# A change to a kernel

A Trainium2 kernel in Tile. Each change is traced through the code before it is run; then its result is given, and at the end why.

## The inputs

From the reference program:

~~~python
D_MODEL = 2048
BATCH = 1
SEQ = 512
DEPTH = 2
MIX = D_MODEL
D_MLA = MIX // 2
D_CONV = MIX - D_MLA
N_HEADS = 8
NOPE_DIM = 128
ROPE_DIM = 64
V_DIM = D_MLA // N_HEADS
QK_DIM = NOPE_DIM + ROPE_DIM
Q_LORA = 512
KV_LORA = 256
ROPE_THETA = 10000.0
Q_BLOCK = 128
CONV_K = 31
IN_COLS = Q_LORA + KV_LORA + ROPE_DIM + D_MLA + 2 * D_CONV + D_CONV
EPS = 1e-6
kernel_name = "hybrid_mla_conformer_conv_headgroups"
_drawn_inputs = setup_inputs
def setup_inputs(seed: int = 0) -> dict:
    key = jax.random.key(seed)
    ks = jax.random.split(key, 24)
    f32 = jnp.float32
    def w(k, shape, fan_in):
        return jax.random.normal(k, shape, f32) * (fan_in ** -0.5)
    def gain(k, shape):
        return 1.0 + 0.05 * jax.random.normal(k, shape, f32)
    def small(k, shape):
        return 0.02 * jax.random.normal(k, shape, f32)
    x = jax.random.normal(ks[0], (BATCH, SEQ, D_MODEL), f32)
    c = jax.random.normal(ks[1], (BATCH, D_MODEL), f32)
    offsets = jax.random.randint(ks[2], (BATCH, 1), 0, 1024, dtype=jnp.int32)
    positions = offsets + jnp.arange(SEQ, dtype=jnp.int32)[None, :]
    return {
        'x': x,
        'c': c,
        'positions': positions,
        'ada_w': w(ks[3], (DEPTH, D_MODEL, 3 * D_MODEL), D_MODEL),
        'ada_b': small(ks[4], (DEPTH, 3 * D_MODEL)),
        'norm_g': gain(ks[5], (DEPTH, D_MODEL)),
        'w_in': w(ks[6], (DEPTH, D_MODEL, IN_COLS), D_MODEL),
        'q_lat_g': gain(ks[7], (DEPTH, Q_LORA)),
        'w_q_up': w(ks[8], (DEPTH, Q_LORA, N_HEADS * QK_DIM), Q_LORA),
        'kv_lat_g': gain(ks[9], (DEPTH, KV_LORA)),
        'w_kv_up': w(ks[10], (DEPTH, KV_LORA, N_HEADS * (NOPE_DIM + V_DIM)), KV_LORA),
        'q_norm_g': gain(ks[11], (DEPTH, QK_DIM)),
        'k_norm_g': gain(ks[12], (DEPTH, QK_DIM)),
        'glu_b': small(ks[13], (DEPTH, 2 * D_CONV)),
        'dw_w': w(ks[14], (DEPTH, CONV_K, D_CONV), CONV_K),
        'dw_b': small(ks[15], (DEPTH, D_CONV)),
        'conv_ln_g': gain(ks[16], (DEPTH, D_CONV)),
        'conv_ln_b': small(ks[17], (DEPTH, D_CONV)),
        'w_pw': w(ks[18], (DEPTH, D_CONV, D_CONV), D_CONV),
        'b_pw': small(ks[19], (DEPTH, D_CONV)),
        'w_out': w(ks[20], (DEPTH, MIX, D_MODEL), MIX),
    }
def setup_inputs(seed=0):
    import zlib
    import numpy as np
    out = dict(_drawn_inputs(seed))
    spreads = {}
    factors = {'ada_b': 3.003,
     'q_lat_g': 8.0,
     'kv_lat_g': 4.418,
     'q_norm_g': 8.0,
     'k_norm_g': 8.0,
     'glu_b': 8.0,
     'dw_b': 6.359,
     'conv_ln_g': 3.281,
     'conv_ln_b': 8.0,
     'b_pw': 6.014}
    for name, (base, spread) in spreads.items():
        noise = np.random.default_rng([zlib.crc32(name.encode()), seed]).standard_normal(out[name].shape)
        drawn = base * np.exp(spread * noise) if base else spread * noise
        out[name] = __import__('jax').numpy.asarray(drawn.astype(out[name].dtype))
    for name, factor in factors.items():
        out[name] = (out[name] * factor).astype(out[name].dtype)
    return out
~~~

## The kernel

This version passes the check below.

~~~python
import math
from contextlib import ExitStack
import concourse.bass as bass
import concourse.tile as tile
from concourse import mybir
from concourse.masks import make_identity
from concourse._compat import with_exitstack
F32 = mybir.dt.float32
F32R = mybir.dt.float32r
I32 = mybir.dt.int32
AF = mybir.ActivationFunctionType
ALU = mybir.AluOpType
AX = mybir.AxisListType
P = 128
S = 512
D = 2048
KC = D // P
NT = S // P
DEPTH = 2
H = 8
DC = 1024
NCC = DC // P
CK = 31
EPS = 1e-6
QKD = 192
SCALE = 1.0 / math.sqrt(QKD)
MASKV = -(2.0 ** 100)
TWO_PI = 2.0 * math.pi
C1 = 6.28125
C2 = float.fromhex("0x1.fb4p-10")
C3 = TWO_PI - C1 - C2
MAGIC = 12582912.0
RSCALE = -27.0 / 1024.0
VOFF = {}
_o = 0
NA = 64
for _n, _w in (("ada_b", 48), ("norm_g", 16), ("qlg", 4), ("kvlg", 2), ("qng", 1), ("kng", 1), ("krg", 1),
               ("krs", 1), ("qrg", 1), ("qrs", 1),
               ("glu_v", 8), ("glu_g", 8), ("dw_b", 8), ("lng", 8), ("lnb", 8), ("bpw", 8), ("dw", 8 * CK)):
    VOFF[_n] = _o
    _o += _w
NV = _o
@with_exitstack
def hybrid_trunk(ctx, tc, xT, c, pos, invf, vec, adaT, w_s, w_t, w_kr, w_q, w_kv, w_pw, w_o, outT):
    nc = tc.nc
    V, A, T = nc.vector, nc.scalar, nc.tensor
    cp = ctx.enter_context(tc.tile_pool(name="cp", bufs=1))
    lp = ctx.enter_context(tc.tile_pool(name="lp", bufs=2))
    wp = ctx.enter_context(tc.tile_pool(name="wp", bufs=2))
    big = ctx.enter_context(tc.tile_pool(name="big", bufs=22))
    mid = ctx.enter_context(tc.tile_pool(name="mid", bufs=1))
    pp = ctx.enter_context(tc.tile_pool(name="pp", bufs=2, space=bass.MemoryType.PSUM))
    dp = ctx.enter_context(tc.tile_pool(name="dp", bufs=1, space=bass.MemoryType.DRAM))
    x1d = dp.tile([KC, P, S], F32, tag="x1d", name="x1d")
    kfd = dp.tile([DEPTH * H, P, NT], F32, tag="kfd", name="kfd")
    cd = dp.tile([NCC // 2, P, 2, S], F32, tag="cd", name="cd")
    uid = [0]
    def nm(s):
        uid[0] += 1
        return f"{s}_{uid[0]}"
    def r4(n):
        return big.tile([P, 2, S], F32R, tag="r4", name=nm(n))
    def r4f(n):
        return big.tile([P, 2, S], F32, tag="r4", name=nm(n))
    def f2(n, tag="t", bufs=2, pool=None):
        if tag == "t":
            return tmp[0].tile([P, S], F32, tag=tag, bufs=tmp[1], name=nm(n))
        return (pool or mid).tile([P, S], F32, tag=tag, bufs=bufs, name=nm(n))
    tmp = [None, 0]
    def use_tmp(pool, bufs):
        tmp[0], tmp[1] = pool, bufs
    NM, NU = 13, 2
    WENG = SENG = nc.gpsimd
    AENG = V
    PENG = (nc.gpsimd, V)
    F0 = (3.25, 2, 2, 1, 0)
    F1 = (3.5, 2.75, 2.25, 1.75, 0)
    VBUD = 1.5
    GL = 2
    K1, KH = 3, 8
    EARLY, NI, MR0, MR = 1, 1, 0.6, 0.7
    GB, GC = 2, (0.8, 0.6, 13)
    ALL = ((0, 8), (8, 8))
    NB = {'mm': 2, 'up': 2, 's': 2, 'pz': 1, 'cv': 1}
    def psum(tag, n):
        return pp.tile([P, S], F32, tag=tag, bufs=NB[tag], name=nm(n))
    WT = ['mm', 'up', 'up']
    wtn = [0]
    def wpsum(n):
        wtn[0] += 1
        return psum(WT[wtn[0] % len(WT)], n)
    def f(ap):
        return ap.bitcast(F32)
    def ms(n):
        return f2(n, "m", NM)
    phase = ExitStack()
    sp = phase.enter_context(tc.tile_pool(name="sp", bufs=1))
    use_tmp(sp, 3)
    ident = cp.tile([P, P], F32, tag="ident", name="ident")
    make_identity(nc, ident)
    ones = cp.tile([P, P], F32, tag="ones", name="ones")
    V.memset(ones, 1.0)
    identr = cp.tile([P, P], F32R, tag="identr", name="identr")
    A.copy(out=identr, in_=ident)
    maskf = f2("maskf")[:, 0:P]
    V.memset(maskf, 0.0)
    nc.gpsimd.affine_select(out=maskf, in_=maskf, compare_op=ALU.is_ge, fill=MASKV, base=0,
                            pattern=[[-1, P]], channel_multiplier=1)
    maskr = cp.tile([P, P], F32R, tag="maskr", name="maskr")
    A.copy(out=maskr, in_=maskf)
    halves = cp.tile([P, 2], F32, tag="halves", name="halves")
    V.memset(halves, 0.0)
    V.memset(halves[0:64, 0:1], 1.0)
    V.memset(halves[64:128, 1:2], 1.0)
    cosT = cp.tile([P, S], F32, tag="cosT", name="cosT")
    sinT = cp.tile([P, S], F32, tag="sinT", name="sinT")
    def rope_tables():
        posi = sp.tile([P, S], I32, tag="t", bufs=3, name="posi")
        nc.sync.dma_start(out=posi, in_=pos.partition_broadcast(P))
        iv = cp.tile([P, 1], F32, tag="iv", name="iv")
        nc.sync.dma_start(out=iv, in_=invf)
        ang, rd = f2("ang"), f2("rd")
        V.tensor_copy(out=ang, in_=posi)
        V.tensor_scalar(out=ang, in0=ang, scalar1=iv, scalar2=None, op0=ALU.mult)
        V.tensor_scalar(out=rd, in0=ang, scalar1=1.0 / TWO_PI, scalar2=MAGIC, op0=ALU.mult, op1=ALU.add)
        V.tensor_scalar(out=rd, in0=rd, scalar1=MAGIC, scalar2=None, op0=ALU.subtract)
        for cc in (C1, C2, C3):
            V.scalar_tensor_tensor(out=ang, in0=rd, scalar=-cc, in1=ang, op0=ALU.mult, op1=ALU.add)
        V.tensor_scalar(out=ang, in0=ang, scalar1=3.1415925, scalar2=-3.1415925, op0=ALU.min, op1=ALU.max)
        A.activation(out=sinT, in_=ang, func=AF.Sin)
        for p0 in (0, 64):
            V.tensor_scalar(out=sinT[p0:p0 + 32], in0=sinT[p0:p0 + 32], scalar1=-1.0, scalar2=None, op0=ALU.mult)
        V.tensor_scalar(out=rd, in0=ang, scalar1=-1.0, scalar2=None, op0=ALU.mult)
        V.tensor_max(out=rd, in0=rd, in1=ang)
        V.tensor_scalar(out=rd, in0=rd, scalar1=-1.0, scalar2=math.pi / 2, op0=ALU.mult, op1=ALU.add)
        A.activation(out=cosT, in_=rd, func=AF.Sin)
    def rsqrt_small(x, y, t, scaled=True):
        V.tensor_scalar(out=y.bitcast(I32), in0=x.bitcast(I32), scalar1=-0.5, scalar2=1597463007.0,
                        op0=ALU.mult, op1=ALU.add)
        V.tensor_mul(out=t, in0=y, in1=x)
        V.tensor_mul(out=t, in0=t, in1=y)
        V.scalar_tensor_tensor(out=t, in0=t, scalar=-10.0 / 3.0, in1=t, op0=ALU.add, op1=ALU.mult)
        V.scalar_tensor_tensor(out=y, in0=t, scalar=5.0, in1=y, op0=ALU.add, op1=ALU.mult)
        V.tensor_mul(out=t, in0=y, in1=x)
        V.tensor_mul(out=t, in0=t, in1=y)
        V.scalar_tensor_tensor(out=y, in0=t, scalar=-64.0 / 3.0, in1=y, op0=ALU.add, op1=ALU.mult)
        if scaled:
            V.tensor_scalar(out=y, in0=y, scalar1=RSCALE, scalar2=None, op0=ALU.mult)
    def token_sums(sq, rhs=None):
        ps, nt = psum("pz", "st"), sq.shape[1] // P
        rhs = ones[0:sq.shape[0], 0:1] if rhs is None else rhs
        w = rhs.shape[1]
        for i in range(nt):
            T.matmul(out=ps[:, i * w:(i + 1) * w], lhsT=sq[:, i * P:(i + 1) * P], rhs=rhs, start=True, stop=True)
        return ps[:, 0:nt] if w == 1 else ps[:, 0:nt * w].rearrange("p (i w) -> p i w", w=w)
    bc_ins = [None, None]
    def token_bc(v, scale=1.0):
        nt = v.shape[1]
        dg = f2("dg")[:, 0:nt * P]
        dgv = dg.rearrange("p (i d) -> p i d", i=nt)
        bc_ins[0] = V.scalar_tensor_tensor(
            out=dgv, in0=ident.unsqueeze(1).to_broadcast([P, nt, P]), scalar=scale,
            in1=v.unsqueeze(2).to_broadcast([P, nt, P]), op0=ALU.mult, op1=ALU.mult)
        pb = psum("pz", "stb")[:, 0:nt * P]
        for i in range(nt):
            T.matmul(out=pb[:, i * P:(i + 1) * P], lhsT=ones, rhs=dgv[:, i], start=True, stop=True)
        return pb
    def token_rsqrt_bc(sqsum, n, out):
        sm = lp.tile([P, 3, sqsum.shape[1] // P], F32, tag="sm", name=nm("sm"))
        V.tensor_scalar(out=sm[:, 0], in0=token_sums(sqsum), scalar1=1.0 / n, scalar2=EPS, op0=ALU.mult, op1=ALU.add)
        rsqrt_small(sm[:, 0], sm[:, 1], sm[:, 2], False)
        pb = token_bc(sm[:, 1], RSCALE)
        A.copy(out=out, in_=pb)
        return pb
    def load_w(src, a, b):
        raw = wp.tile([P, 1024], F32, tag="raw", bufs=3, name=nm("raw"))
        rawv = raw[:, :a * b].rearrange("p (a b) -> p a b", a=a)
        nc.sync.dma_start(out=rawv, in_=src)
        return rawv
    def split_w(rawv, eng, pool=None):
        a, b = rawv.shape[1:]
        hi = wp.tile([P, 512], F32R, tag="hi", bufs=4, name=nm("hi"))
        lo = (pool or wp).tile([P, 512], F32R, tag="lo", bufs=1 if pool else 3, name=nm("lo"))
        hiv = hi[:, :a * b].rearrange("p (a b) -> p a b", a=a)
        lov = lo[:, :a * b].rearrange("p (a b) -> p a b", a=a)
        A.copy(out=hiv, in_=rawv)
        i = eng.tensor_tensor(out=lov, in0=rawv, in1=f(hiv), op=ALU.subtract)
        if eng is nc.gpsimd:
            tc.keep_in_program_order(i)
        return hiv, lov
    def mm3(ps, whi, wlo, mhi, mlo, start, stop):
        T.matmul(out=ps, lhsT=whi, rhs=mhi, start=start, stop=False)
        T.matmul(out=ps, lhsT=whi, rhs=mlo, start=False, stop=False)
        T.matmul(out=ps, lhsT=wlo, rhs=mhi, start=False, stop=stop)
    def wtile(ps, src, mov, spans, eng):
        for k0, nk in spans:
            raw = load_w(src[:, k0:k0 + nk, :], nk, P)
            for q in range(0, nk, 4):
                hi, lo = split_w(raw[:, q:q + 4], eng)
                for k in range(k0 + q, k0 + q + 4):
                    mm3(ps, hi[:, k - k0 - q], lo[:, k - k0 - q], mov[k][:, 0], mov[k][:, 1],
                        k == spans[0][0], k == sum(spans[-1]) - 1)
                yield
    bgq = []
    extra = [None]
    def bg(budget):
        while bgq and budget > 0:
            cost, fn = bgq.pop(0)
            fn()
            budget -= cost
    avec, lvec, mods = [], [None], []
    for l in range(DEPTH):
        t = lp.tile([P, NA], F32, tag="avec", name=nm("avec"))
        nc.sync.dma_start(out=t, in_=vec[l, :, 0:NA])
        avec.append(t)
        mods.append(lp.tile([P, 48], F32, tag="mod", name=nm("mod")))
    def vv(l, n, j=0, w=1):
        o = VOFF[n] + j
        return avec[l][:, o:o + w] if o < NA else lvec[0][:, o - NA:o - NA + w]
    class Gemv:
        def __init__(self, pool, bufs):
            self.pool, self.bufs = pool, bufs
            self.cb = pool.tile([P, D], F32, tag="cb", bufs=1, name=nm("cb"))
            row = pool.tile([P, D], F32, tag="ada", bufs=bufs, name=nm("crow"))[0:1]
            nc.sync.dma_start(out=row, in_=c.unsqueeze(0))
            for n in range(D // S):
                z = psum("s", "cb")
                T.matmul(out=z, lhsT=ones[0:1, :], rhs=row[:, n * S:(n + 1) * S], start=True, stop=True)
                A.activation(out=self.cb[:, n * S:(n + 1) * S], in_=z, func=AF.Silu)
        def block(self, l, b):
            t = self.pool.tile([P, D], F32, tag="ada", bufs=self.bufs, name=nm("ada"))
            nc.sync.dma_start(out=t, in_=adaT[l, b])
            V.tensor_tensor_reduce(out=t, in0=t, in1=self.cb, scale=1.0, scalar=vv(l, "ada_b", b),
                                   op0=ALU.mult, op1=ALU.add, accum_out=mods[l][:, b:b + 1])
    def shift(l, j):
        return mods[l][:, j:j + 1]
    def gs(l, j):
        return mods[l][:, 16 + j:17 + j]
    def gate(l, j):
        return mods[l][:, 32 + j:33 + j]
    def make_gs(l, j, w=1):
        sl = mods[l][:, 16 + j:16 + j + w]
        V.scalar_tensor_tensor(out=sl, in0=sl, scalar=1.0, in1=vv(l, "norm_g", j, w), op0=ALU.add, op1=ALU.mult)
    def make_h(l, j, x, rstd, h=None, tk=slice(0, S)):
        h = r4("h") if h is None else h
        hi, lo, x = h[:, 0, tk], h[:, 1, tk], x[:, tk]
        V.scalar_tensor_tensor(out=x, in0=x, scalar=gs(l, j), in1=rstd, op0=ALU.mult, op1=ALU.mult)
        A.activation(out=hi, in_=x, func=AF.Identity, bias=shift(l, j))
        bc_ins[1] = V.scalar_tensor_tensor(out=lo, in0=x, scalar=shift(l, j), in1=f(hi), op0=ALU.add,
                                           op1=ALU.subtract)
        return h
    HALF = [slice(0, S // 2), slice(S // 2, S)]
    def square_sum(acc, x, j):
        if j == 0:
            A.activation(out=acc, in_=x, func=AF.Square)
        else:
            sq = f2("sq")[:, 0:x.shape[1]]
            A.activation(out=sq, in_=x, func=AF.Square)
            V.tensor_add(out=acc, in0=acc, in1=sq)
    def first_x():
        xs = []
        acc, acc2 = ms("acc"), ms("acc2")
        for j in range(0, KC, 2):
            t = r4f("x")
            nc.sync.dma_start(out=t, in_=xT[j:j + 2].rearrange("k p t -> p k t"))
            for e in range(2):
                square_sum((acc, acc2)[e], t[:, e], j)
                xs.append(t[:, e])
        V.tensor_add(out=acc, in0=acc, in1=acc2)
        return xs, acc
    def layer(l, xs, rstd, rpsum):
        last = l == DEPTH - 1
        lvec[0] = lp.tile([P, NV - NA], F32, tag="lvec", bufs=1, name=nm("lvec"))
        nc.sync.dma_start(out=lvec[0], in_=vec[l, :, NA:NV])
        vt = lambda n, j=0, w=1: vv(l, n, j, w)
        tags = [t for t in ("up", "mm", "s", "cv", "pz") for _ in range(NB[t])]
        def chunk(tiles, src, hj, start, stop):
            raw = load_w(src, 8, P)
            for q in (0, 4):
                hi, lo = split_w(raw[:, q:q + 4], SENG)
                for n in range(4):
                    mm3(tiles[q + n], hi[:, n], lo[:, n], hj[:, 0], hj[:, 1], start, stop)
        def w_first(j):
            return w_s[l, j].rearrange("p (a b) -> p a b", a=8)
        h, part = [], [None] * H
        if l == 0:
            def modulated(j):
                if j >= EARLY:
                    scale0(j)
                g.block(0, j)
                h.append(make_h(0, j, xs[j], rstd if j else rpsum[0]))
            def park(tiles, where):
                for n in range(8):
                    p = where(n)
                    (A.copy if n % 2 else V.tensor_copy)(out=p, in_=tiles[n])
                    yield p
            def modulate_to(m):
                while len(h) < min(int(m), KC):
                    if len(h) < NI:
                        with tc.issue_after(rstd_ins.ins):
                            modulated(len(h))
                    else:
                        modulated(len(h))
            first = [psum(t, "z") for t in tags]
            for j in range(K1):
                modulate_to(j + 1)
                chunk(first, w_first(j), h[j], j == 0, j == K1 - 1)
            held = list(park(first, lambda n: ms("held") if n < 2 else f2("held", "held", 6, sp)))
            mg = [psum(t, "z") for t in tags]
            for j in range(KH):
                modulate_to(max(j + 1, K1 + MR0 * (j + 1)))
                chunk(mg, w_t[l, 0:H, :, j, :].rearrange("a p b -> p a b"), h[j], j == 0, j == KH - 1)
            part = list(park(mg, lambda n: ms("part")))
            first = [psum(t, "z") for t in tags]
            for j in range(K1, KC):
                modulate_to(max(j + 1, K1 + MR0 * KH + MR * (j + 1 - K1)))
                chunk(first, w_first(j), h[j], j == K1, j == KC - 1)
            for n in range(8):
                V.tensor_add(out=held[n], in0=first[n], in1=held[n])
                first[n] = held[n]
            rope_tables()
        else:
            ws = []
            for j in range(2):
                raw = load_w(w_first(j), 8, P)
                ws.append([split_w(raw[:, q:q + 4], SENG, extra[0] if j and q else None) for q in (0, 4)])
                h.append(r4("h"))
            first = [psum(t, "z") for t in tags[:7]]
            def early(n, tk):
                for j in range(2):
                    hi, lo = ws[j][n // 4]
                    mm3(first[n][:, tk], hi[:, n % 4], lo[:, n % 4], h[j][:, 0, tk], h[j][:, 1, tk], j == 0, False)
            for i, (tk, rs) in enumerate(zip(HALF, rpsum)):
                for j in range(2):
                    make_h(l, j, xs[j], rs if j == 0 else rstd[:, tk], h[j], tk)
                for j in range(2):
                    for n in range(7):
                        hi, lo = ws[j][n // 4]
                        mm3(first[n][:, tk], hi[:, n % 4], lo[:, n % 4], h[j][:, 0, tk], h[j][:, 1, tk], i == 0 and j == 0, False)
            first.append(psum(tags[7], "z"))
            early(7, slice(0, S))
            h_ins = bc_ins[1]
            for j in range(2, KC):
                h.append(make_h(l, j, xs[j], rstd))
                if todo:
                    with tc.issue_after(h_ins.ins):
                        gemv[0].block(*todo.pop(0))
                chunk(first, w_first(j), h[j], False, j == KC - 1)
        while last and todo:
            gemv[0].block(*todo.pop(0))
        sstat = lp.tile([P, 3, 2, NT], F32, tag="sstat", name=nm("sstat"))
        lat = []
        sacc = [ms("qss"), ms("kvss")]
        for n in range(6):
            z = first[n]
            gcol = vt("qlg", n) if n < 4 else vt("kvlg", n - 4)
            t = r4("lat")
            A.activation(out=t[:, 0], in_=z, func=AF.Copy, scale=gcol)
            V.scalar_tensor_tensor(out=t[:, 1], in0=z, scalar=gcol, in1=f(t[:, 0]), op0=ALU.mult, op1=ALU.subtract)
            square_sum(sacc[n // 4], z, n % 4)
            lat.append(t)
        lat_q, lat_kv = lat[:4], lat[4:]
        mout = [None] * H
        u_tiles = [None] * NCC
        glub = lp.tile([P, 8], F32, tag="glub", name=nm("glub"))
        V.tensor_scalar(out=glub, in0=vt("glu_g", 0, 8), scalar1=0.5, scalar2=None, op0=ALU.mult)
        def mg_tile(j):
            z = psum("mm", "mg")
            yield from wtile(z, w_t[l, j], h, ALL if part[j] is None else ((KH, KC - KH),), WENG)
            if part[j] is not None:
                V.tensor_add(out=part[j], in0=z, in1=part[j])
                z = part[j]
            m = part[j] if part[j] is not None else ms("mg")
            th = f2("mth")
            A.activation(out=th, in_=z, func=AF.Tanh, scale=0.5)
            V.scalar_tensor_tensor(out=m, in0=th, scalar=1.0, in1=z, op0=ALU.add, op1=ALU.mult)
            mout[j] = m
        def glu_gate(j, zg):
            while j - done[0] >= NU:
                bg(0.1)
            u = mid.tile([P, S + CK - 1], F32, tag="u", bufs=NU, name=nm("u"))
            V.memset(u[:, 0:CK - 1], 0.0)
            A.activation(out=u[:, CK - 1:], in_=zg, func=AF.Tanh, scale=0.5, bias=glub[:, j:j + 1])
            A.activation(out=u[:, CK - 1:], in_=u[:, CK - 1:], func=AF.Copy, scale=0.5, bias=0.5)
            u_tiles[j] = u
        def glu_val(j, zv):
            u = u_tiles[j]
            V.scalar_tensor_tensor(out=u[:, CK - 1:], in0=zv, scalar=vt("glu_v", j), in1=u[:, CK - 1:],
                                   op0=ALU.add, op1=ALU.mult)
        csum = ms("csum")
        done = [0]
        def conv_ops(j):
            u = u_tiles[j]
            box = []
            def tap(k):
                w = vt("dw", j * CK + k)
                if k == 0:
                    box.append(psum("cv", "cv"))
                    V.tensor_scalar(out=box[0], in0=u[:, 0:S], scalar1=w, scalar2=vt("dw_b", j),
                                    op0=ALU.mult, op1=ALU.add)
                else:
                    if k == CK - 1:
                        box.append(mid.tile([P, S], F32, tag="co", bufs=1, name=nm("co")))
                    V.scalar_tensor_tensor(out=box[-1], in0=u[:, k:k + S], scalar=w, in1=box[0],
                                           op0=ALU.mult, op1=ALU.add)
            def end():
                done[0] += 1
                o = box[1]
                nc.sync.dma_start(out=cd[j // 2, :, j % 2], in_=o)
                if j == 0:
                    A.copy(out=csum, in_=o)
                else:
                    V.tensor_add(out=csum, in0=csum, in1=o)
            bgq.extend((0.6, lambda k=k: tap(k)) for k in range(CK))
            bgq.append((0.6, end))
        def conv_tile(j):
            for fn, is_gate in ((glu_gate, 1), (glu_val, 0)):
                z = psum("mm", "z")
                yield from wtile(z, w_t[l, 8 + 2 * (j - 1) + is_gate], h, ALL, WENG)
                fn(j, z)
            conv_ops(j)
        def first_conv():
            glu_gate(0, first[7])
            glu_val(0, first[6])
            conv_ops(0)
        phase.close()
        ap = phase.enter_context(tc.tile_pool(name=f"ap{l}", bufs=1))
        use_tmp(ap, 3)
        def filler():
            for j in range(H):
                yield from mg_tile(j)
                if 2 <= j:
                    yield from conv_tile(j - 1)
            yield from conv_tile(7)
        filling = filler()
        due = [0]
        def fill(n):
            due[0] += n
            while due[0] >= 1:
                due[0] -= 1
                if next(filling, 0) is None:
                    bg(VBUD)
        FA, FB, FC, FD, FE = F0 if l == 0 else F1
        kz = psum("mm", "kz")
        for k0 in (0, 8):
            raw = load_w(w_kr[l, :, k0:k0 + 8, :], 8, 64)
            for q in (0, 4):
                cb = wp.tile([P, 4, P], F32R, tag="hi", bufs=4, name=nm("krw"))
                A.copy(out=cb[:, :, 0:64], in_=raw[:, q:q + 4])
                V.tensor_sub(out=cb[:, :, 64:128], in0=raw[:, q:q + 4], in1=f(cb[:, :, 0:64]))
                for k in range(4):
                    kk = k0 + q + k
                    if kk:
                        T.matmul(out=kz[0:64], lhsT=cb[:, k, 0:64], rhs=h[kk][:, 1], start=False, stop=False)
                    T.matmul(out=kz, lhsT=cb[:, k, :], rhs=h[kk][:, 0], start=kk == 0, stop=kk == KC - 1)
                    if kk == 0:
                        T.matmul(out=kz[0:64], lhsT=cb[:, k, 0:64], rhs=h[kk][:, 1], start=False, stop=False)
        k1, k2 = f2("k1"), f2("k2")
        A.copy(out=k2[0:64], in_=kz[64:128])
        V.tensor_add(out=k1[0:64], in0=kz[0:64], in1=k2[0:64])
        fill(GL)
        first_conv()
        fill(FA - GL)
        rlat = lp.tile([P, 2, NT], F32, tag="rlat", name=nm("rlat"))
        rlat2 = lp.tile([P, 2, NT], F32, tag="rlat2", name=nm("rlat2"))
        for q, n in ((0, 512), (1, 256)):
            V.tensor_scalar(out=sstat[:, 0, q], in0=token_sums(sacc[q]), scalar1=1.0 / n, scalar2=EPS,
                            op0=ALU.mult, op1=ALU.add)
        rsqrt_small(sstat[:, 0], rlat, sstat[:, 2])
        V.tensor_mul(out=rlat2, in0=rlat, in1=rlat)
        V.tensor_mul(out=sstat[:, 1, 1], in0=sstat[:, 0, 1], in1=rlat[:, 1])
        def rotate(x, n, g, gs, out):
            sw = f2("sw")
            for p0 in range(0, n, 64):
                A.copy(out=sw[p0:p0 + 32], in_=x[p0 + 32:p0 + 64])
                A.copy(out=sw[p0 + 32:p0 + 64], in_=x[p0:p0 + 32])
            V.scalar_tensor_tensor(out=out[0:n], in0=x[0:n], scalar=g[0:n], in1=cosT[0:n], op0=ALU.mult, op1=ALU.mult)
            V.scalar_tensor_tensor(out=sw[0:n], in0=sw[0:n], scalar=gs[0:n], in1=sinT[0:n], op0=ALU.mult, op1=ALU.mult)
            V.tensor_add(out=out[0:n], in0=out[0:n], in1=sw[0:n])
        krs = lp.tile([P, NT], F32, tag="krs", name=nm("krs"))
        RK = ap.tile([P, 2, S], F32R, tag="RK", name=nm("RK"))
        ksq = f2("ksq")
        A.activation(out=ksq[0:64], in_=k1[0:64], func=AF.Square)
        V.tensor_copy(out=krs, in_=token_sums(ksq[0:64]))
        kr = f2("kr", "pr", 2, ap)
        rotate(k1, 64, vt("krg"), vt("krs"), kr)
        V.tensor_mul(out=kr[0:64], in0=token_bc(sstat[:, 1, 1])[0:64], in1=kr[0:64])
        for p0 in (0, 64):
            A.copy(out=RK[p0:p0 + 64, 0], in_=kr[0:64])
            V.tensor_sub(out=RK[p0:p0 + 64, 1], in0=kr[0:64], in1=f(RK[0:64, 0]))
        def split_evac(z, g, tag, n):
            t = ap.tile([P, 2, S], F32R, tag=tag, bufs=2, name=nm(n))
            A.activation(out=t[:, 0], in_=z, func=AF.Copy, scale=g)
            V.scalar_tensor_tensor(out=t[:, 1], in0=z, scalar=g, in1=f(t[:, 0]), op0=ALU.mult, op1=ALU.subtract)
            return t
        pair = {}
        def rope_queries(p):
            raw = load_w(w_q[l, p, :, 8:12], 4, P)
            hi, lo = split_w(raw, AENG)
            z = psum("up", "qz")
            for k in range(4):
                mm3(z, hi[:, k], lo[:, k], lat_q[k][:, 0], lat_q[k][:, 1], k == 0, k == 3)
            sq = f2("rsq", "rsq", 1, ap)
            for e in range(2):
                A.activation(out=sq[64 - 64 * e:128 - 64 * e], in_=z[64 * e:64 * e + 64], func=AF.Square)
            qr = f2("qr")
            rotate(z, P, vt("qrg"), vt("qrs"), qr)
            R = []
            for e in range(2):
                r = ap.tile([P, S], F32R, tag="R", bufs=3, name=nm("R"))
                a, b = slice(64 * e, 64 * e + 64), slice(64 - 64 * e, 128 - 64 * e)
                A.copy(out=r[a], in_=qr[a])
                V.tensor_sub(out=r[b], in0=qr[a], in1=f(r[a]))
                R.append(r)
            return R, sq
        def up_head(hd):
            p, e = hd // 2, hd % 2
            if e == 0:
                pair["R"], pair["sq"] = rope_queries(p)
            F, G = f2("F"), f2("G")
            kp_, qp_ = slice(64 * e, 64 * e + 64), slice(64 - 64 * e, 128 - 64 * e)
            hi, lo = split_w(load_w(w_kv[l, p, :, 2 * e:2 * e + 2], 2, P), AENG)
            z = psum("up", "kz")
            for k in range(2):
                mm3(z, hi[:, k], lo[:, k], lat_kv[k][:, 0], lat_kv[k][:, 1], k == 0, k == 1)
            A.activation(out=F[kp_], in_=z[kp_], func=AF.Square)
            A.activation(out=G[kp_], in_=z[qp_], func=AF.Square)
            KT = split_evac(z, vt("kng"), "KT", "KT")
            hi, lo = split_w(load_w(w_q[l, p, :, 4 * e:4 * e + 4], 4, P), AENG)
            z = psum("up", "qz")
            for k in range(4):
                mm3(z, hi[:, k], lo[:, k], lat_q[k][:, 0], lat_q[k][:, 1], k == 0, k == 3)
            A.activation(out=F[qp_], in_=z[qp_], func=AF.Square)
            A.activation(out=G[qp_], in_=z[kp_], func=AF.Square)
            QT = split_evac(z, vt("qng"), "QT", "QT")
            V.tensor_add(out=F, in0=F, in1=G)
            V.tensor_add(out=F[qp_], in0=F[qp_], in1=pair["sq"][qp_])
            return KT, QT, pair["R"][e], F
        def factors(hd, st):
            e = hd % 2
            pst = lp.tile([P, 3, NT, 2], F32, tag="pst", name=nm("pst"))
            ms_, y, t = (pst[:, q] for q in range(3))
            b2 = lambda a: a.unsqueeze(2)
            V.tensor_mul(out=ms_[:, :, 0:1], in0=st[:, :, e:e + 1], in1=b2(rlat2[:, 1]))
            V.tensor_mul(out=ms_[:, :, 1:2], in0=st[:, :, 1 - e:2 - e], in1=b2(rlat2[:, 0]))
            V.tensor_add(out=ms_[:, :, 0:1], in0=ms_[:, :, 0:1], in1=b2(krs))
            V.tensor_scalar(out=ms_, in0=ms_, scalar1=1.0 / QKD, scalar2=EPS, op0=ALU.mult, op1=ALU.add)
            rsqrt_small(ms_, y, t)
            sc = lp.tile([P, NT], F32, tag="sc", name=nm("sc"))
            V.scalar_tensor_tensor(out=sc, in0=y[:, :, 1], scalar=SCALE, in1=rlat[:, 0], op0=ALU.mult, op1=ALU.mult)
            kft = lp.tile([P, NT], F32, tag="kft", name=nm("kft"))
            V.tensor_mul(out=kft, in0=y[:, :, 0], in1=rlat[:, 1])
            nc.sync.dma_start(out=kfd[l * H + hd], in_=kft)
            kf = ap.tile([P, S], F32, tag="kf", bufs=2, name=nm("kf"))
            nc.sync.dma_start(out=kf, in_=kfd[l * H + hd].rearrange("t i -> (t i)").partition_broadcast(P))
            return kf.rearrange("p (t i) -> p i t", i=NT), sc
        def up_values(p):
            raw = load_w(w_kv[l, p, :, 4:8], 4, P)
            hi, lo = split_w(raw, AENG)
            vt4 = [mid.tile([P, 2, 256], F32R, tag="m", bufs=NM, name=nm("v")) for _ in range(4)]
            vhv = [vt4[i // 2][:, i % 2] for i in range(NT)]
            vlv = [vt4[2 + i // 2][:, i % 2] for i in range(NT)]
            for i in range(NT):
                tk = slice(i * P, (i + 1) * P)
                z = psum("up", "vz")[:, 0:256]
                for k in range(2):
                    wh, wl = (a[:, 2 * k:2 * k + 2].rearrange("p e d -> p (e d)") for a in (hi, lo))
                    T.matmul(out=z, lhsT=lat_kv[k][:, 0, tk], rhs=wh, start=k == 0, stop=False)
                    T.matmul(out=z, lhsT=lat_kv[k][:, 1, tk], rhs=wh, start=False, stop=False)
                    T.matmul(out=z, lhsT=lat_kv[k][:, 0, tk], rhs=wl, start=False, stop=k == 1)
                A.activation(out=vhv[i], in_=z, func=AF.Copy, scale=rlat[:, 1, i:i + 1])
                V.scalar_tensor_tensor(out=vlv[i], in0=z, scalar=rlat[:, 1, i:i + 1], in1=f(vhv[i]),
                                       op0=ALU.mult, op1=ALU.subtract)
            return vhv, vlv
        def attend(e, KT, QT, R, kf, sc):
            pt = ap.tile([P, 2, 2, 5 * P], F32R, tag="pt", name=nm("pt"))
            sm = lp.tile([P, 4, NT], F32, tag="smx", name=nm("smx"))
            rh = slice(64 * e, 64 * e + 64)
            for i in range(NT):
                fill(FD)
                n = (i + 1) * P
                tk = slice(i * P, n)
                z = psum("s", "sc")
                T.matmul(out=z[:, :n], lhsT=QT[:, 0, tk], rhs=KT[:, 0, :n], start=True, stop=False)
                T.matmul(out=z[:, :n], lhsT=QT[:, 1, tk], rhs=KT[:, 0, :n], start=False, stop=False)
                T.matmul(out=z[:, :n], lhsT=QT[:, 0, tk], rhs=KT[:, 1, :n], start=False, stop=False)
                T.matmul(out=z[:, tk], lhsT=identr, rhs=maskr, start=False, stop=False)
                T.matmul(out=z[:, :n], lhsT=R[:, tk], rhs=RK[:, 0, :n], start=False, stop=False)
                T.matmul(out=z[:, :n], lhsT=R[rh, tk], rhs=RK[rh, 1, :n], start=False, stop=True)
                mx, nb, sums, rec = (sm[:, q, i:i + 1] for q in range(4))
                scl = sc[:, i:i + 1]
                pr = f2("pr", "pr", 2, ap)
                V.tensor_tensor_reduce(out=pr[:, :n].rearrange("p (i t) -> p i t", t=P),
                                       in0=z[:, :n].rearrange("p (i t) -> p i t", t=P), in1=kf[:, :i + 1], scale=1.0, scalar=-3.4e38,
                                       op0=ALU.mult, op1=ALU.max, accum_out=mx)
                V.tensor_scalar(out=nb, in0=mx, scalar1=scl, scalar2=-1.0, op0=ALU.mult, op1=ALU.mult)
                A.activation(out=pr[:, :n], in_=pr[:, :n], func=AF.Exp, scale=scl, bias=nb, accum_out=sums)
                V.reciprocal(out=rec, in_=sums)
                V.tensor_scalar(out=pr[:, :n], in0=pr[:, :n], scalar1=rec, scalar2=None, op0=ALU.mult)
                z2 = psum("pz", "pz")
                order = {0: [0], 1: [0, 1], 2: [0, 1, 2], 3: [0, 1, 3, 2]}[i]
                for s_, b in enumerate(order):
                    T.transpose(out=z2[:, s_ * P:(s_ + 1) * P], in_=pr[:, b * P:(b + 1) * P], identity=ident)
                z2v = z2.rearrange("p (b q) -> p b q", b=NT)
                def evac(s0, ns, dsts):
                    A.copy(out=dsts(0), in_=z2v[:, s0:s0 + ns])
                    V.tensor_sub(out=dsts(1), in0=z2v[:, s0:s0 + ns], in1=f(dsts(0)))
                if i == 0:
                    evac(0, 1, lambda q: pt[:, q, 0:1, 0:P])
                else:
                    flat = lambda q: pt[:, q].rearrange("p r c -> p (r c)")
                    o0, o1 = i * P, 640 + (i - 1) * P
                    evac(0, 2, lambda q: pair_ap(flat(q), o0, o1 - o0))
                    if i == 2:
                        evac(2, 1, lambda q: pt[:, q, 1:2, 3 * P:4 * P])
                    if i == 3:
                        evac(2, 2, lambda q: pair_ap(flat(q), 4 * P, 640))
            return pt
        def values(hd, pt, vhv, vlv):
            e = hd % 2
            z = psum("up", "pv")
            for b in range(NT):
                mov = {0: (0, 0), 1: (1, 0), 2: (1, 3 * P), 3: (0, 4 * P)}[b]
                nq = (NT - b) * P
                o = z[:, b * P:S]
                ph = pt[:, 0, mov[0], mov[1]:mov[1] + nq]
                pl = pt[:, 1, mov[0], mov[1]:mov[1] + nq]
                es = slice(e * P, (e + 1) * P)
                T.matmul(out=o, lhsT=vhv[b][:, es], rhs=ph, start=b == 0, stop=False)
                T.matmul(out=o, lhsT=vhv[b][:, es], rhs=pl, start=False, stop=False)
                T.matmul(out=o, lhsT=vlv[b][:, es], rhs=ph, start=False, stop=b == NT - 1)
            m = mout[hd]
            V.scalar_tensor_tensor(out=m, in0=z, scalar=0.5, in1=m, op0=ALU.mult, op1=ALU.mult)
        def pair_ap(flat, off, step):
            a = flat[:, off:off + P]
            return bass.AP(a.tensor, a.offset, [list(a.ap[0]), [step, 2], [1, P]])
        cur = up_head(0)
        fill(FA)
        fac = factors(0, token_sums(cur[3], halves))
        for hd in range(H):
            if hd % 2 == 0:
                vv_ = up_values(hd // 2)
            fill(FB)
            if hd < H - 1:
                nxt = up_head(hd + 1)
            fill(FC)
            if hd < H - 1:
                nfac = factors(hd + 1, token_sums(nxt[3], halves))
            pt = attend(hd % 2, *cur[:3], *fac)
            values(hd, pt, *vv_)
            fill(FE)
            cur, fac = nxt, nfac
        fill(100)
        phase.close()
        bp = phase.enter_context(tc.tile_pool(name=f"bp{l}", bufs=1))
        use_tmp(bp, 2)
        mean, vacc, crs = ms("mean"), ms("vacc"), ms("crs")
        ctile = []
        def ln_mean():
            V.tensor_scalar(out=csum, in0=csum, scalar1=1.0 / DC, scalar2=None, op0=ALU.mult)
            pm = psum("pz", "pm")
            T.matmul(out=pm, lhsT=ones, rhs=csum, start=True, stop=True)
            A.copy(out=mean, in_=pm)
        def ln_center(j):
            if j % 2 == 0:
                t = bp.tile([P, 2, S], F32, tag="c", bufs=4, name=nm("c"))
                nc.sync.dma_start(out=t, in_=cd[j // 2])
                ctile.extend((t[:, 0], t[:, 1]))
            V.tensor_sub(out=ctile[j], in0=ctile[j], in1=mean)
            square_sum(vacc, ctile[j], j)
        def ln_silu(j):
            V.tensor_mul(out=ctile[j], in0=ctile[j], in1=crs)
            A.activation(out=ctile[j], in_=ctile[j], func=AF.Silu, scale=vt("lng", j), bias=vt("lnb", j))
        bgq.append((2.0, ln_mean))
        for j in range(NCC):
            bgq.append((1.2, lambda j=j: ln_center(j)))
        bgq.append((3.0, lambda: token_rsqrt_bc(vacc, DC, crs)))
        for j in range(NCC):
            bgq.append((0.8, lambda j=j: ln_silu(j)))
        if not last:
            gemv.append(Gemv(bp, GB))
        def more(n):
            owed[0] += 0 if last else n
            while owed[0] > 0.999 and len(todo) > KC:
                gemv[0].block(*todo.pop(0))
                owed[0] -= 1
        cg = []
        for j in range(NCC):
            more(GC[0])
            z = wpsum("cg")
            for _ in wtile(z, w_t[l, 22 + j], h, ALL, WENG):
                bg(VBUD)
            if j % 2 == 0:
                t = r4f("cg")
            A.activation(out=t[:, j % 2], in_=z, func=AF.Silu)
            cg.append(t[:, j % 2])
        bg(1e9)
        u2 = []
        for j in range(NCC):
            t = r4("u2")
            A.copy(out=t[:, 0], in_=ctile[j])
            V.tensor_sub(out=t[:, 1], in0=ctile[j], in1=f(t[:, 0]))
            u2.append(t)
        def cat_split(src):
            t = r4("cat")
            A.copy(out=t[:, 0], in_=src)
            V.tensor_sub(out=t[:, 1], in0=src, in1=f(t[:, 0]))
            return t
        ccat = []
        for j in range(NCC):
            more(GC[1])
            z = wpsum("pw")
            for _ in wtile(z, w_pw[l, j], u2, ((0, 8),), PENG[l]):
                pass
            y = f2("y")
            V.scalar_tensor_tensor(out=y, in0=z, scalar=vt("bpw", j), in1=cg[j], op0=ALU.add, op1=ALU.mult)
            ccat.append(cat_split(y))
        cat = [cat_split(mout[j]) for j in range(H)] + ccat
        nxs = []
        nacc = None if last else ms("nacc")
        rate = (len(todo) - KC - owed[0] + 0.5) / GC[2]
        for j in range(KC):
            more(rate)
            z = wpsum("wo")
            xr = f2("xr", "xr", 2, bp)
            nc.sync.dma_start(out=xr, in_=xT[j] if l == 0 else x1d[j])
            if j == KC - 1:
                t = xr if last else ms("x1")
                ws = [(k0 + q, split_w(raw[:, q:q + 4], V, bp if k0 == 0 and q else None)) for k0 in (8, 0)
                      for raw in (load_w(w_o[l, j][:, k0:k0 + 8, :], 8, P),) for q in (0, 4)]
                rstd, rpsum = None if last else ms("rstd"), []
                for tk in HALF:
                    if tk.start:
                        z = psum("s", "wo")
                    for i, (k0, (hi, lo)) in enumerate(ws):
                        for k in range(4):
                            mm3(z[:, tk], hi[:, k], lo[:, k], cat[k0 + k][:, 0, tk], cat[k0 + k][:, 1, tk],
                                i == 0 and k == 0, i == 3 and k == 3)
                    V.scalar_tensor_tensor(out=t[:, tk], in0=z[:, tk], scalar=gate(l, j), in1=xr[:, tk],
                                           op0=ALU.mult, op1=ALU.add)
                    nc.sync.dma_start(out=(outT if last else x1d)[j][:, tk], in_=t[:, tk])
                    if not last:
                        square_sum(nacc[:, tk], t[:, tk], j)
                        rpsum.append(token_rsqrt_bc(nacc[:, tk], D, rstd[:, tk]))
                if not last:
                    nxs.append(t)
                    extra[0] = bp
                break
            for _ in wtile(z, w_o[l, j], cat, ((8, 8), (0, 8)), PENG[l]):
                pass
            if last:
                t = xr
            elif j < 12:
                if j % 2 == 0:
                    tp = r4f("x1")
                t = tp[:, j % 2]
            else:
                t = ms("x1")
            V.scalar_tensor_tensor(out=t, in0=z, scalar=gate(l, j), in1=xr, op0=ALU.mult, op1=ALU.add)
            nc.sync.dma_start(out=outT[j] if last else x1d[j], in_=t)
            if not last:
                nxs.append(t)
                square_sum(nacc, t, j)
        assert last or len(todo) == KC
        if not last:
            make_gs(l + 1, 0, 16)
        return (nxs, rstd, rpsum) if not last else None
    g = Gemv(sp, 3)
    todo = [(0, 32 + j) for j in range(KC)] + [(1, j) for j in range(48)]
    gemv, owed = [], [0]
    xs, acc = first_x()
    def scale0(j):
        g.block(0, 16 + j)
        make_gs(0, j)
    for j in range(EARLY):
        scale0(j)
    rstd0 = ms("rstd")
    state = (xs, rstd0, [token_rsqrt_bc(acc, D, rstd0)])
    rstd_ins = bc_ins[0]
    for l in range(DEPTH):
        state = layer(l, *state)
    phase.close()
_INS = ["xT", "c", "pos", "invf", "vec", "adaT", "w_s", "w_t", "w_kr", "w_q", "w_kv", "w_pw", "w_o"]
def layout(x, c, positions, ada_w, ada_b, norm_g, w_in, q_lat_g, w_q_up, kv_lat_g, w_kv_up, q_norm_g, k_norm_g,
           glu_b, dw_w, dw_b, conv_ln_g, conv_ln_b, w_pw, b_pw, w_out):
    import numpy as np
    L = DEPTH
    a = {}
    a["xT"] = x[0].T.reshape(KC, P, S)
    a["c"] = c[0]
    a["pos"] = positions[0]
    invf = (1.0 / (np.float32(10000.0) ** (np.arange(0, 64, 2, dtype=np.float32) / np.float32(64)))).astype(np.float32)
    a["invf"] = np.tile(invf, 4).reshape(P, 1)
    col = lambda v: v.reshape(L, -1, P).transpose(0, 2, 1)
    kr, qr = k_norm_g[:, P:], q_norm_g[:, P:]
    dup = lambda v: np.concatenate([v, v], axis=1)
    swap = lambda v: np.concatenate([v[:, 32:], v[:, :32]], axis=1)
    a["vec"] = np.concatenate([
        col(ada_b), col(norm_g), col(q_lat_g), col(kv_lat_g), col(q_norm_g[:, :P]), col(k_norm_g[:, :P]), col(dup(kr)),
        col(dup(swap(kr))), col(dup(qr)), col(dup(swap(qr))),
        col(glu_b[:, :DC]), col(glu_b[:, DC:]), col(dw_b), col(conv_ln_g), col(conv_ln_b), col(b_pw),
        dw_w.reshape(L, CK, NCC, P).transpose(0, 3, 2, 1).reshape(L, P, NCC * CK)], axis=2)
    a["adaT"] = ada_w.transpose(0, 2, 1).reshape(L, 48, P, D)
    q, kv, kr, mg, val, gt, cgt = np.split(w_in, [512, 768, 832, 1856, 2880, 3904], axis=2)
    rows = lambda w: w.reshape(L, -1, P, w.shape[2])
    a["w_s"] = np.concatenate([rows(q), rows(kv), rows(val)[..., :P], rows(gt)[..., :P]], axis=3)
    tiles = lambda w: w.reshape(L, -1, P, w.shape[2] // P, P).transpose(0, 3, 2, 1, 4)
    vg = np.stack([tiles(val), tiles(gt)], axis=2).reshape(L, 16, P, KC, P)
    a["w_t"] = np.concatenate([tiles(mg), vg[:, 2:], tiles(cgt)], axis=1)
    a["w_kr"] = rows(kr).transpose(0, 2, 1, 3)
    w = w_q_up.reshape(L, 4, P, 4, 2, QKD).transpose(0, 3, 2, 4, 1, 5)
    rope = w[..., P:].transpose(0, 1, 2, 4, 3, 5).reshape(L, 4, P, 1, 4, P)
    a["w_q"] = np.concatenate([w[..., :P], rope], axis=3).reshape(L, 4, P, 12, P)
    w = w_kv_up.reshape(L, 2, P, 4, 2, 2, P)
    kv_k, kv_v = w[..., 0, :].transpose(0, 3, 2, 4, 1, 5), w[..., 1, :].transpose(0, 3, 2, 1, 4, 5)
    a["w_kv"] = np.concatenate([kv_k, kv_v], axis=3).reshape(L, 4, P, 8, P)
    a["w_pw"] = tiles(w_pw)
    a["w_o"] = tiles(w_out)
    return {n: np.ascontiguousarray(a[n]) for n in _INS}
def kernel(**inputs):
    import numpy as np
    import concourse.bacc as bacc
    from concourse.bass_utils import run_bass_kernel_spmd
    nc = bacc.Bacc("TRN2", target_bir_lowering=False, num_devices=1)
    lay = layout(**{k: np.asarray(v) for k, v in inputs.items()})
    arrays, args = {}, []
    for n in _INS:
        arrays[f"in_{n}_dram"] = lay[n]
        args.append(nc.dram_tensor(f"in_{n}_dram", lay[n].shape, mybir.dt.from_np(lay[n].dtype), kind="ExternalInput").ap())
    out = nc.dram_tensor("out_0_dram", (KC, P, S), F32, kind="ExternalOutput").ap()
    with tile.TileContext(nc) as tc:
        hybrid_trunk(tc, *args, out)
    r = run_bass_kernel_spmd(nc, [arrays], core_ids=[0])
    got = r.results[0]["out_0_dram"]
    return np.ascontiguousarray(got.reshape(D, S).T).reshape(1, S, D)
~~~

## The check

Each version is built for the chip and then run in the instruction-level simulator with its race detector on. The run must end, and the outputs must be finite and agree with the reference within bounds. A version can fail by a data race, a semaphore race, a deadlock, NaN or inf, wrong values, a read of memory that it has not written, or a refusal by the build. The simulator fills memory that was never written with NaN and refuses most reads of bytes that still belong to an earlier tile. Tile gives a tile its slot at its first write; tiles of one tag take their slots in the order in which the code first writes them, while other ready work may be reordered; a deadlock over slots is found when the kernel is built.

## Change 1, to the kernel above

~~~diff
--- before.py
+++ after.py
@@ -478,7 +478,11 @@
             V.scalar_tensor_tensor(out=sw[0:n], in0=sw[0:n], scalar=gs[0:n], in1=sinT[0:n], op0=ALU.mult, op1=ALU.mult)
             V.tensor_add(out=out[0:n], in0=out[0:n], in1=sw[0:n])
         krs = lp.tile([P, NT], F32, tag="krs", name=nm("krs"))
-        RK = ap.tile([P, 2, S], F32R, tag="RK", name=nm("RK"))
+        RK = ap.tile([P, 3, S], F32R, tag="RK", name=nm("RK"))
+        zero = f2("zero")
+        V.memset(zero, 0.0)
+        A.copy(out=RK[64:128, 1], in_=zero[64:128])
+        A.copy(out=RK[0:64, 2], in_=zero[0:64])
         ksq = f2("ksq")
         A.activation(out=ksq[0:64], in_=k1[0:64], func=AF.Square)
         V.tensor_copy(out=krs, in_=token_sums(ksq[0:64]))
@@ -487,7 +491,7 @@
         V.tensor_mul(out=kr[0:64], in0=token_bc(sstat[:, 1, 1])[0:64], in1=kr[0:64])
         for p0 in (0, 64):
             A.copy(out=RK[p0:p0 + 64, 0], in_=kr[0:64])
-            V.tensor_sub(out=RK[p0:p0 + 64, 1], in0=kr[0:64], in1=f(RK[0:64, 0]))
+            V.tensor_sub(out=RK[p0:p0 + 64, 1 + p0 // 64], in0=kr[0:64], in1=f(RK[0:64, 0]))
         def split_evac(z, g, tag, n):
             t = ap.tile([P, 2, S], F32R, tag=tag, bufs=2, name=nm(n))
             A.activation(out=t[:, 0], in_=z, func=AF.Copy, scale=g)
@@ -575,7 +579,6 @@
         def attend(e, KT, QT, R, kf, sc):
             pt = ap.tile([P, 2, 2, 5 * P], F32R, tag="pt", name=nm("pt"))
             sm = lp.tile([P, 4, NT], F32, tag="smx", name=nm("smx"))
-            rh = slice(64 * e, 64 * e + 64)
             for i in range(NT):
                 fill(FD)
                 n = (i + 1) * P
@@ -586,7 +589,7 @@
                 T.matmul(out=z[:, :n], lhsT=QT[:, 0, tk], rhs=KT[:, 1, :n], start=False, stop=False)
                 T.matmul(out=z[:, tk], lhsT=identr, rhs=maskr, start=False, stop=False)
                 T.matmul(out=z[:, :n], lhsT=R[:, tk], rhs=RK[:, 0, :n], start=False, stop=False)
-                T.matmul(out=z[:, :n], lhsT=R[rh, tk], rhs=RK[rh, 1, :n], start=False, stop=True)
+                T.matmul(out=z[:, :n], lhsT=R[:, tk], rhs=RK[:, 1 + e, :n], start=False, stop=True)
                 mx, nb, sums, rec = (sm[:, q, i:i + 1] for q in range(4))
                 scl = sc[:, i:i + 1]
                 pr = f2("pr", "pr", 2, ap)
@@ -821,7 +824,7 @@
     import numpy as np
     import concourse.bacc as bacc
     from concourse.bass_utils import run_bass_kernel_spmd
-    nc = bacc.Bacc("TRN2", target_bir_lowering=False, num_devices=1)
+    nc = bacc.Bacc("TRN2", target_bir_lowering=False, num_devices=1, dynamic_dma_scratch_size=1024)
     lay = layout(**{k: np.asarray(v) for k, v in inputs.items()})
     arrays, args = {}, []
     for n in _INS:
~~~

### Trace

1. The hunks, in order.
 - `RK` in pool `ap` (tag RK, bufs=1) grows from `[P, 2, S]` to `[P, 3, S]`. A new `zero = f2("zero")` takes a slot of tag `t` in `ap` (bufs=3). A memset fills it, and two ScalarE copies write `RK[64:128, 1]` and `RK[0:64, 2]`.
 - The subtract in the `p0` loop now writes plane `1 + p0 // 64`.
 - `rh` is removed.
 - The last score matmul uses `R[:, tk]` and `RK[:, 1 + e, :n]`, with 128 contraction rows instead of 64. It writes PSUM tag `s`, as before.
 - `Bacc` gets `dynamic_dma_scratch_size=1024`.

2. Who writes each part of `RK`?
 - Plane 0: `A.copy(out=RK[p0:p0 + 64, 0], in_=kr[0:64])` at p0=0 and p0=64 fills rows 0-63 and 64-127.
 - Plane 1: the subtract at p0=0 has index 1+0=1 and fills rows 0-63. The zero copy fills rows 64-127.
 - Plane 2: the subtract at p0=64 has index 1+1=2 and fills rows 64-127. The zero copy fills rows 0-63.
 All six half-planes are written once, over all 512 columns. Nothing unwritten is left for a matmul to read, and no two writers overlap.

3. Do the halves line up with `R`? In `rope_queries`, `a` is rows 64e to 64e+63 and holds the rounded query. `b` is the other half and holds the remainder.
 - e=0: R rows 0-63 are hi and rows 64-127 are lo. `RK[:, 1]` is k_lo on rows 0-63 and zero on 64-127. The product is q_hi·k_lo + q_lo·0.
 - e=1: hi is on rows 64-127. `RK[:, 2]` has k_lo on rows 64-127 and zero on 0-63. The product is again q_hi·k_lo.
 The old line computed the same sum from `R[rh, tk]` and `RK[rh, 1, :n]`. The extra terms are finite values times 0, because both halves of every `R` tile are written before `R.append(r)`. Heads 0, 3 and 7 pass hd % 2 = 0, 1 and 1, so plane 1 or 2 is picked to match `pair["R"][e]`.

4. Is the remainder right in both planes? `V.tensor_sub(... in0=kr[0:64], in1=f(RK[0:64, 0]))` reads plane 0 rows 0-63, which were written at p0=0 before either subtract. At p0=64 its output starts at partition 64 while both inputs start at partition 0. The two SBUF inputs share a start quadrant, so the VectorE hang rule in the Trainium skill's VectorE page (two SBUF inputs in different quadrants) does not apply.

5. Are the new operands legal?
 - `V.memset(zero, 0.0)` writes an F32 SBUF tile of 128 partitions.
 - `A.copy` reads F32 at partitions 64 and 0 and writes F32R at the same partitions. It is the same rounding copy form that makes `identr` and `maskr`, so the matmul operand comes from an instruction writing F32R.
 - The matmul has lhsT [128,128], rhs [128,n] with n = 128, 256, 384, 512, and out z[:, :n]. At n=512 that is 2048 bytes, one bank. Both operands start at partition 0.
 Legal in each case.

6. Does the accumulation group still hold? The first matmul has start=True on `z[:, :n]` and the later ones start=False. The last has stop=True over the same columns and all 128 output partitions. The changed matmul alters contraction rows only, so the bank bits behave as before. It also no longer switches to a half-height row group at base 64. No PSUM tile was added.

7. Can `zero` jam tag `t`, which has three slots? Just before it, `k2` was last read by the add into `k1`. In layer 0 `fill(FA - GL)` writes one `mth` tile, and it is read by the gate multiply that follows it. `k1` is held until `rotate`. So `k1` takes one slot and `zero` takes another.
 Its two readers need only the fresh `RK` slot of the pool opened this layer. The last reader stands before `ksq` is first written. `ksq` then needs one slot, and later `sw` and `dg` one each, while `k1` holds one. No first write waits on a reader placed behind it. In layer 1 the pool `ap1` is new and the same count holds.

8. Is the memset-to-copy order across VectorE and ScalarE covered? Both name the tile `zero`, and Tile records the write then the read. Slot reuse by a later tile of tag `t` waits on the release after both copies. `RK` readers in `attend` on TensorE depend on both the copies and the subtracts through the same tile. Covered.

9. Space in the `ap` phase, in bytes per partition.
 - cp: four 512-byte tiles, cosT and sinT 4096, halves and iv 64 padded: 6208.
 - lp: sm 128, avec 512, mod 384, lvec 308·4=1232 padded to 1248, sstat 192, glub 64, rlat 64, rlat2 64, krs 64, pst 192, sc 64, kft 64, smx 128: 3168.
 - wp: 12288 + 8192 + 6144 = 26624.
 - big: 22·4096 = 90112.
 - mid: 26624 + 2·2176 + 2048 = 33024.
 Base: 159136.
 ap before: t 6144, RK 4096, pr 4096, KT 8192, QT 8192, rsq 2048, R 6144, kf 4096, pt 10240, together 53248. The total is 212384.
 The Trainium skill's SBUF page gives 224 KiB less a 16 KiB descriptor scratch, 212992, so 608 were free. With RK at 6144 the total is 214432, which is 1440 over that old limit.

10. Does the last hunk cover it? With the scratch at 1024 bytes the room is 229376 - 1024 = 228352, leaving 13920 free. The sp phase needs 159136 + 6144 + 12288 + 8192 + 24576 = 210336. The bp phase is 159136 + 4096 + 16384 + 8192 + 16384 + 4096 + 2048 = 210336. Both fit as well.

11. Who uses the shrunken scratch? The Trainium skill's DMA page places descriptor rings there only for DMAs issued from GpSimd; the SP path has no SBUF ring. Every `dma_start` printed is `nc.sync.dma_start`. GpSimd does only `affine_select`, identity building and subtracts. No printed line puts a descriptor in the carveout, so an overflow has no source. Whether the builder sets a floor on that size is not printed.

12. Weighing. Values, coverage, slots and legality all close. The riskiest new access is the full-height read `RK[:, 1 + e, :n]`, closed by the two zero copies into `RK[64:128, 1]` and `RK[0:64, 2]`. The space overrun of 1440 bytes is closed by `dynamic_dma_scratch_size=1024`, with no GpSimd DMA to need the room. A clean pass is expected, with slight doubt left on the scratch setting.

Verdict before the run: it passes the check (chance of passing: 92 in 100).

### Result

The version passed the check. It also gave the right result on a Trainium2 chip.

## Why change 1 passed

A near version was refused by the build:

~~~text
ValueError: Not enough space for pool "ap0" with 54 kb per partition, max_allocated=0 in MemoryType.SB. There was 52.4375 kb per partition left
  Pool allocated at kernel.py:427
  line 835, in kernel: hybrid_trunk(tc, *args, out)
~~~

From that version to this one:

~~~diff
--- before.py
+++ after.py
@@ -825,5 +825,5 @@
     import concourse.bacc as bacc
     from concourse.bass_utils import run_bass_kernel_spmd
-    nc = bacc.Bacc("TRN2", target_bir_lowering=False, num_devices=1)
+    nc = bacc.Bacc("TRN2", target_bir_lowering=False, num_devices=1, dynamic_dma_scratch_size=1024)
     lay = layout(**{k: np.asarray(v) for k, v in inputs.items()})
     arrays, args = {}, []
~~~

The build's space check is where this version could most easily have broken. `RK` as `[P, 3, S]` takes 6144 bytes per partition instead of 4096. The layer pool then needs 6144 + 6144 + 4096 + 8192 + 8192 + 2048 + 6144 + 4096 + 10240 = 55296 bytes, the "54 kb" of the message.

The near version had 52.4375 kb = 53696 bytes left and was refused, 1600 bytes short. Its only differing line lacks `dynamic_dma_scratch_size=1024`. By the Trainium skill's SBUF page the scratch is 16 KiB. If the argument returns 15360 of those bytes, 69056 are left and 13760 stay free. The message and the argument pin the cause; the exact return is arithmetic, not run.

Little is given up: the skill's DMA page ties the SBUF rings to GpSimd DMAs, and every printed `dma_start` is on `nc.sync`.

The values hold because the copies into `RK[64:128, 1]` and `RK[0:64, 2]` put zeros against the remainder half of `R`. `RK[:, 1 + e, :n]` therefore adds only the rounded query times the key remainder. The simulator run passed, and the chip run gave the right result.

The trace in hindsight. Steps 9 and 10 decided it: the third plane overflows the old room and the smaller scratch makes it fit.

Step 9, "so 608 were free", is false: 53696 - 53248 = 448. Its "1440 over that old limit", repeated in step 12, is 1600. Step 10's "leaving 13920 free" becomes 13760. All three miss the same 160 bytes. Step 9's totals of 212384 and 214432 and step 10's two totals of 210336 rest on the same base; both phases of step 10 still fit. The listed tiles do add up to 159136; with the message's 53696 left that makes 212832, 160 under the page's 212992, and no printed line names the rest.

Step 11 left open whether the builder sets a floor on the scratch; the result settles that 1024 is accepted here. The value and slot steps 2 to 8 stand.

To carry over. When a change grows a tile in a nearly full SBUF and also shrinks the DMA scratch, add up the pool in bytes against both limits, and check that no DMA is issued from GpSimd, whose descriptor rings use that scratch.
